# A change to a kernel

A Trainium2 kernel in Tile. Each change is traced through the code before it is run; then its result is given, and at the end why.

## The inputs

From the reference program:

~~~python
D_MODEL = 1024
BATCH = 1
SEQ = 1024
DEPTH = 1
CHUNK = 64
N_META = 16
D_MIX = D_MODEL
D_ATTN = D_MIX // 2
HEAD_DIM = 64
N_HEADS = D_ATTN // HEAD_DIM
D_POOL = D_MIX - D_ATTN
POOL_WINDOWS = (2, 4, 8, 16)
N_POOL_GROUPS = len(POOL_WINDOWS)
POOL_GROUP_DIM = D_POOL // N_POOL_GROUPS
D_IN = 3 * D_ATTN + N_HEADS + D_POOL
D_FF = ((8 * D_MODEL + 3 * 256 - 1) // (3 * 256)) * 256
Q_BLOCK = 128
EPS = 1e-6
kernel_name = "hymba_fox_poolformer_block"
_drawn_inputs = setup_inputs
def setup_inputs(seed: int = 0) -> dict:
    key = jax.random.key(seed)
    ks = jax.random.split(key, 16)
    x = jax.random.normal(ks[0], (BATCH, SEQ, D_MODEL), jnp.float32)
    meta_tokens = jax.random.normal(ks[1], (N_META, D_MODEL), jnp.float32)
    norm1_w = 1.0 + 0.05 * jax.random.normal(ks[2], (DEPTH, D_MODEL), jnp.float32)
    w_in = jax.random.normal(ks[3], (DEPTH, D_MODEL, D_IN), jnp.float32) * D_MODEL ** -0.5
    w_in = w_in.at[:, :, 3 * D_ATTN:3 * D_ATTN + N_HEADS].multiply(0.1)
    b_fgate = 2.0 + 2.0 * jax.random.uniform(ks[4], (DEPTH, N_HEADS), jnp.float32)
    q_norm_w = 1.0 + 0.05 * jax.random.normal(ks[5], (DEPTH, HEAD_DIM), jnp.float32)
    k_norm_w = 1.0 + 0.05 * jax.random.normal(ks[6], (DEPTH, HEAD_DIM), jnp.float32)
    w_pool = jax.random.normal(ks[7], (DEPTH, N_POOL_GROUPS, POOL_GROUP_DIM, POOL_GROUP_DIM),
                               jnp.float32) * POOL_GROUP_DIM ** -0.5
    pool_scale = 1.0 + 0.1 * jax.random.normal(ks[8], (DEPTH, D_POOL), jnp.float32)
    w_out = jax.random.normal(ks[9], (DEPTH, D_MIX, D_MODEL), jnp.float32) * D_MIX ** -0.5
    norm2_w = 1.0 + 0.05 * jax.random.normal(ks[10], (DEPTH, D_MODEL), jnp.float32)
    w_gate = jax.random.normal(ks[11], (DEPTH, D_MODEL, D_FF), jnp.float32) * D_MODEL ** -0.5
    w_up = jax.random.normal(ks[12], (DEPTH, D_MODEL, D_FF), jnp.float32) * D_MODEL ** -0.5
    w_down = jax.random.normal(ks[13], (DEPTH, D_FF, D_MODEL), jnp.float32) * D_FF ** -0.5
    return {"x": x, "meta_tokens": meta_tokens, "norm1_w": norm1_w, "w_in": w_in,
            "b_fgate": b_fgate, "q_norm_w": q_norm_w, "k_norm_w": k_norm_w,
            "w_pool": w_pool, "pool_scale": pool_scale, "w_out": w_out,
            "norm2_w": norm2_w, "w_gate": w_gate, "w_up": w_up, "w_down": w_down}
def setup_inputs(seed=0):
    import zlib
    import numpy as np
    out = dict(_drawn_inputs(seed))
    spreads = {}
    factors = {'q_norm_w': 6.835, 'k_norm_w': 6.639}
    for name, (base, spread) in spreads.items():
        noise = np.random.default_rng([zlib.crc32(name.encode()), seed]).standard_normal(out[name].shape)
        drawn = base * np.exp(spread * noise) if base else spread * noise
        out[name] = __import__('jax').numpy.asarray(drawn.astype(out[name].dtype))
    for name, factor in factors.items():
        out[name] = (out[name] * factor).astype(out[name].dtype)
    return out
~~~

## The kernel

This version passes the check below. Parts that the changes do not touch are left out, as marked.

~~~python
from contextlib import ExitStack
import concourse.bass as bass
import concourse.tile as tile
from concourse import mybir
from concourse._compat import with_exitstack
FT = mybir.dt.float32
FR = mybir.dt.float32r
AF = mybir.ActivationFunctionType
OP = mybir.AluOpType
AX = mybir.AxisListType
D = 1024
KT = D // 128
META = 16
SEQ = 1024
L = META + SEQ
NH = 8
HD = 64
NP = NH // 2
FF = 2816
NF = FF // 128
ST = 9
EPS = 1e-6
BIG = 1e30
CH3 = ((0, 348), (348, 346), (694, 346))
CHQ = ((16, 512), (528, 512))
FCH = 3
LA = 3
MAXN = {0: (2, 0, 0), 1: (0, 2, 2, 2, 2, 2, 2)}
SUBV = 2
MID = 1
AGE = 2
FILL = [0] * 8 + [14 / 40] * 8
@with_exitstack
def block_kernel(ctx, tc, hT, n1w, w_f, w_v, w_u, w_qk, b_f, qnw, knw, w_pool, pscale, w_out, n2w, w_g, w_up, w_d, outT):
    nc = tc.nc
    U = ctx.enter_context(tc.tile_pool(name="U", bufs=1))
    PSP = ctx.enter_context(tc.tile_pool(name="PSP", bufs=8, space=bass.MemoryType.PSUM))
    ctx.enter_context(tc.manual_schedule())
    NU, NHS, NAUX = 40, 12, 3
    cnt = [0]
    def nm(s):
        cnt[0] += 1
        return f"{s}_{cnt[0]}"
    def ut(cols, dt=FT, s="u"):
        return U.tile([128, cols], dt, tag="u", bufs=NU, padded_shape=None, name=nm(s))
    def hs(cols, dt=FT, s="h"):
        return U.tile([128, cols], dt, tag="hs", bufs=NHS, name=nm(s))
    def ps(s="ps"):
        return PSP.tile([128, 512], FT, tag="ps", name=nm(s))
    def const(shape, dt, s):
        return U.tile(shape, dt, name=s, bufs=1)
    def f(ap):
        return ap.bitcast(FT)
    mm = nc.tensor.matmul
    V, A, G = nc.vector, nc.scalar, nc.gpsimd
    def table(i):
        A.add_instruction(mybir.InstLoadActFuncSet(name=nc.get_next_instruction_name(), engine=mybir.EngineType.Activation,
                                                   act_func_set_id=i, ins=[], outs=[]))
# ... lines 59 to 61 left out
    G.affine_select(identf, onesf, pattern=[[1, 128]], compare_op=OP.is_equal, fill=0.0, base=0, channel_multiplier=-1)
    ident = const([128, 128], FR, "ident")
    V.tensor_copy(ident, identf)
    ones = const([128, 128], FR, "ones")
    V.tensor_copy(ones, onesf)
    tri = const([128, 128], FT, "tri")
    G.affine_select(tri, onesf, pattern=[[1, 128]], compare_op=OP.is_ge, fill=0.0, base=0, channel_multiplier=-1)
# ... lines 69 to 75 left out
    G.affine_select(maskf, maskf, pattern=[[1, 128]], compare_op=OP.is_ge, fill=-BIG, base=0, channel_multiplier=-1)
# ... lines 77 to 82 left out
    G.affine_select(sel, sel, pattern=[[1, 8]], compare_op=OP.is_equal, fill=0.0, base=0, channel_multiplier=-1)
# ... lines 84 to 87 left out
    n2 = const([128, KT], FT, "n2")
# ... lines 89 to 92 left out
    nc.sync.dma_start(n1, n1w)
    def split_w(stage, cols, mk, he, le):
        h, l = mk(cols, FR, "wh"), mk(cols, FR, "wl")
        if he is A:
            A.activation(h, stage, AF.Copy)
        else:
            he.tensor_copy(h, stage)
        le.tensor_tensor(l, stage, f(h), op=OP.subtract)
        return h, l
    def load(src, cols, mk, eng=None):
        t = mk(cols, FT, "wst")
        (eng or nc.sync).dma_start(t, src)
        return t
    def aux(cols, dt=FT, s="ax"):
        return U.tile([128, cols], dt, tag="aux", bufs=NAUX, name=nm(s))
    def rsqrt_newton(g, t, tmp, e1=None):
        (e1 or V).tensor_tensor(tmp, t, g, op=OP.mult)
        V.scalar_tensor_tensor(tmp, tmp, -0.5, g, op0=OP.mult, op1=OP.mult)
        V.scalar_tensor_tensor(g, tmp, 1.5, g, op0=OP.add, op1=OP.mult)
# ... lines 112 to 118 left out
    def prep_v(i):
        s = load(w_v[:, 2 * i:2 * i + 2, :].rearrange("p k f -> p (k f)"), 1024, aux)
        wv.append(split_w(s, 1024, ut, A, V))
# ... lines 122 to 124 left out
    def wk0_split(W):
        A.activation(wk0h[:, W], wk0s[:, W], AF.Copy)
        V.tensor_tensor(wk0l[:, W], wk0s[:, W], f(wk0h)[:, W], op=OP.subtract)
# ... lines 128 to 131 left out
    for k in range(KT):
        xs = ut(L, FT, "xs")
# ... lines 134 to 158 left out
        s0, s1 = k == 0, k == KT - 1
        W = slice(128 * k, 128 * k + 128)
# ... lines 161 to 175 left out
    V.tensor_scalar(kw, kw, 8.0, None, op0=OP.mult)
# ... lines 177 to 181 left out
    def v_mm(j):
        sz = min(128, L - 128 * j)
        T = slice(128 * j, 128 * j + sz)
        p = ps("v")
        for k in range(KT):
            vh, vl = wv[k // 2]
            W = slice(512 * (k % 2), 512 * (k % 2) + 512)
            mm(p[:sz], xh[k][:, T], vh[:, W], start=k == 0, stop=False)
            mm(p[:sz], xh[k][:, T], vl[:, W], start=False, stop=False)
            mm(p[:sz], xl[k][:, T], vh[:, W], start=False, stop=k == KT - 1)
        return p
    def v_evac(j, p):
        sz = min(128, L - 128 * j)
        A.activation(v32[j // 2][:sz, 512 * (j % 2):512 * (j % 2) + 512], p[:sz], AF.Copy, scale=rcol[:sz, j:j + 1])
# ... lines 196 to 211 left out
    A.activation(rcol, rcol, AF.Exp, scale=-0.5)
# ... lines 213 to 219 left out
    later = []
    def qk_evac(p, n, cols, w, out):
        h, l, s = hs(n, FR, "sqh"), hs(n, FR, "sql"), hs(n, FT, "sq")
        A.activation(h, p[:, :n], AF.Square)
        A.activation(s, p[:, :n], AF.Square)
        V.tensor_tensor(l, s, f(h), op=OP.subtract)
        def rest():
# ... lines 227 to 233 left out
            G.tensor_tensor(s2, t, g, op=OP.mult)
            def last():
                V.scalar_tensor_tensor(s2, s2, -0.5, g, op0=OP.mult, op1=OP.mult)
                V.scalar_tensor_tensor(g, s2, 1.5, g, op0=OP.add, op1=OP.mult)
                V.scalar_tensor_tensor(out, p[:, :n], w, g, op0=OP.mult, op1=OP.mult)
            later.append(last)
        later.append(rest)
    def run_later(now):
        for g in now:
            g()
# ... lines 244 to 251 left out
    KAT = []
# ... lines 253 to 265 left out
        V.tensor_scalar(mn, z, 0.0, None, op0=OP.min)
        V.scalar_tensor_tensor(d, mn, 2.0, z, op0=OP.mult, op1=OP.subtract)
        A.activation(d, d, AF.Exp)
        table(5)
        A.activation(d, d, AF.Ln, bias=1.0)
        table(6)
        lf = hs(72, FT, "lf")
        V.tensor_tensor(lf, mn, d, op=OP.subtract)
# ... lines 274 to 302 left out
    order = [("q", 0)] + [(c, i) for i in range(1, NP - 1) for c in "kq"]
    order += [("u", g) for g in (3, 2, 1, 0)] + [("k", NP - 1), ("q", NP - 1)]
    staged = []
    def load_w(x):
        c, i = order[x]
        return load((w_u[i] if c == "u" else w_qk[2 * i + (c == "k")]).rearrange("p k f -> p (k f)"), 1024, aux)
# ... lines 309 to 325 left out
    def proj_mm(w, o, n):
        wh, wl = w
        p = ps("pj")
        for k in range(KT):
            W = slice(128 * k, 128 * k + 128)
            mm(p[:, :n], wh[:, W], xh[k][:, o:o + n], start=k == 0, stop=False)
            mm(p[:, :n], wl[:, W], xh[k][:, o:o + n], start=False, stop=False)
            mm(p[:, :n], wh[:, W], xl[k][:, o:o + n], start=False, stop=k == KT - 1)
        return p
    pooled, late_u, psplit = [None] * 4, [], {}
    def pool(g, u):
        src = u
        for i in range(g + 1):
            w = 1 << i
            lo = 2 * w - 1
            dst = ut(L, FT, "uw")
            G.tensor_tensor(dst[:, lo:], src[:, lo:], src[:, lo - w:L - w], op=OP.add)
            src = dst
        pooled[g] = u[:, META:]
        def last():
            V.scalar_tensor_tensor(pooled[g], src[:, META:], 1.0 / (2 << g), pooled[g], op0=OP.mult, op1=OP.subtract)
        late_u.append(last)
    v_evac(ST - 1, vp)
    for x, (c, i) in enumerate(order):
# ... lines 350 to 356 left out
        if x + 1 == len(order):
# ... lines 358 to 360 left out
            for k in range(KT):
                W = slice(128 * k, 128 * k + 128)
# ... lines 363 to 395 left out
    def pool_map(g):
        ph, pl = psplit[g]
        h, l = ut(SEQ, FR, "mph"), ut(SEQ, FR, "mpl")
        W = slice(128 * g, 128 * g + 128)
        for b in range(2):
            S = slice(512 * b, 512 * b + 512)
# ... lines 402 to 408 left out
    h2 = [None] * KT
    mixa = []
    def out_mm(mix, w, half):
        p = ps("o")
        S = slice(512 * half, 512 * half + 512)
        n = len(mix)
        for k, (h, l) in enumerate(mix):
            W = slice(128 * k, 128 * k + 128)
            mm(p, w[0][:, W], h[:, S], start=k == 0, stop=False)
            mm(p, w[1][:, W], h[:, S], start=False, stop=False)
            mm(p, w[0][:, W], l[:, S], start=False, stop=k == n - 1)
        return p
    fill_q = []
    split_done = []
    jobs = []
    def out_load(x):
        mix_of, ks, m, first = jobs[x]
        n = 128 * sum(k1 - k0 for k0, k1 in ks)
        s, o = (hs if n <= 512 else aux)(n, FT, "wos"), 0
        for k0, k1 in ks:
            nc.sync.dma_start(s[:, o:o + 128 * (k1 - k0)], w_out[m, :, k0:k1, :].rearrange("p k f -> p (k f)"))
            o += 128 * (k1 - k0)
        if first:
            h2[m] = ut(SEQ, FT, "h2")
            nc.sync.dma_start(h2[m], hT[:, m, META:])
        return s
    def out_split(s):
        n = s.shape[1]
        if n > 512:
            return split_w(s, n, aux, A, G)
        t = aux(2 * n, FR, "wo")
        h, l = t[:, :n], t[:, n:]
        A.activation(h, s, AF.Copy)
        G.tensor_tensor(l, s, f(h), op=OP.subtract)
        return h, l
    wo = {}
    def fill(n):
        while n and fill_q and fill_q[0][0] <= len(split_done):
            fill_q.pop(0)[1]()
            n -= 1
    def out_job(x, b, p=None):
        mix_of, ks, m, first = jobs[x]
# ... lines 451 to 456 left out
        S = slice(512 * b, 512 * b + 512)
        V.tensor_tensor(h2[m][:, S], p, h2[m][:, S], op=OP.add)
        if b == 1:
            wo.pop(x)
            if x + 1 < len(jobs):
                wo[x + 1] = out_split(wo[x + 1])
    def out_fill(need, mix_of, ks, ms, first):
        for m in ms:
            x = len(jobs)
            jobs.append((mix_of, ks, m, first))
            fill_q.extend([(need, lambda x=x: out_job(x, 0)), (need, lambda x=x: out_job(x, 1))])
# ... lines 468 to 477 left out
    SE = V
    def stack(h):
        q, k = q32[h // 2], k32[h // 2]
        dma = nc.sync.dma_start
        T, B = slice(0, 64), slice(64, 128)
        R, O = (T, B) if h % 2 == 0 else (B, T)
        t = []
        def start():
            t.extend([ut(SEQ, FR, "Q1"), ut(SEQ, FR, "Q2"), ut(L, FR, "K1"), ut(L, FR, "K2")])
            dma(f(t[1])[64:66], f(KAT[0])[4 * h + 2:4 * h + 4, :SEQ])
            dma(f(t[3])[64:68], f(KAT[0])[4 * h:4 * h + 4])
        def kc(o, n):
            C = slice(o, o + n)
            A.activation(t[2][R, C], k[R, C], AF.Copy)
            dma(f(t[3])[T, C], f(t[2])[R, C])
            if h % 2:
                dma(f(t[2])[T, C], f(t[2])[B, C])
        def qc(o, n):
            C = slice(o, o + n)
            A.activation(t[0][R, C], q[R, C], AF.Copy)
            dma(f(t[0])[O, C], f(t[0])[R, C])
        def ql(o, n):
            C = slice(o, o + n)
            SE.tensor_tensor(t[1][T, C], q[R, C], f(t[0])[R, C], op=OP.subtract)
        def kl(o, n):
            C = slice(o, o + n)
            SE.tensor_tensor(t[2][B, C], k[R, C], f(t[2])[R, C], op=OP.subtract)
            if o:
                heads[h] = tuple(t)
        bg.extend([start, lambda: kc(0, 520), lambda: kc(520, 520), lambda: qc(0, 512), lambda: qc(512, 512),
                   lambda: ql(0, 512), lambda: kl(0, 520), lambda: ql(512, 512), lambda: kl(520, 520)])
    def vsplit(h):
        for j, a, e in ((0, 0, 2), (2, 0, 2), (4, 0, 1), (5, 1, 2), (6, 0, 2), (8, 0, 1)):
            def piece(j=j, a=a, e=e):
                sz = min(128, L - 128 * j)
                src = v32[j // 2].rearrange("p (a c) -> p a c", c=512)[:sz, a:e, 64 * h:64 * h + 64]
                t, J = vhb[h % 2][j // 5], slice(j % 5, j % 5 + e - a)
                A.activation(t[:sz, J, 0:64], src, AF.Copy)
                G.tensor_tensor(t[:sz, J, 128:192], src, f(t)[:sz, J, 0:64], op=OP.subtract)
            bg.append(piece)
    bg = []
    def background(n):
        while n and bg:
            bg.pop(0)()
            n -= 1
    mparts = {}
    def mx_steps(h, b):
        Q1, Q2, K1, K2 = heads[h]
        mp = U.tile([128, 4, 3], FT, tag="mp", bufs=3, name=nm("mp"))
# ... lines 527 to 529 left out
        for a in range(4):
            i = 4 * b + a
            T = slice(128 * i, 128 * i + 128)
# ... lines 533 to 536 left out
            for c, n in enumerate(sizes):
                def step(T=T, o=o, n=n, a=a, c=c, last=c == nch - 1):
                    p = ps("s")
                    mm(p[:, :n], Q1[:, T], K1[:, o:o + n], start=True, stop=False)
                    mm(p[:, :n], Q2[0:66, T], K2[0:66, o:o + n], start=False, stop=True)
                    if last:
                        V.tensor_tensor_reduce(p[:, :n], p[:, :n], maskB[:, 512 - n:], 1.0, -3e38, OP.add, OP.max,
                                               accum_out=mp[:, a, c:c + 1])
                    else:
                        V.tensor_reduce(mp[:, a, c:c + 1], p[:, :n], op=OP.max, axis=AX.X)
# ... lines 547 to 550 left out
    def mt(h, b):
        Q2 = heads[h][1]
        mc = Mc[mcount[0] % 2]
        mcount[0] += 1
        mx = U.tile([128, 4], FT, tag="mx", bufs=3, name=nm("mx"))
        V.tensor_reduce(mx, mparts[h, b], op=OP.max, axis=AX.X)
        V.tensor_scalar(mc[:, :, 66:67], mx[:, :, None], -1.0, None, op0=OP.mult)
        V.scalar_tensor_tensor(mc[:, :, 67:68], mx[:, :, None], -1.0, f(mc)[:, :, 66:67], op0=OP.mult, op1=OP.subtract)
        def fin():
            p = ps("mt")
            for a in range(4):
                nc.tensor.transpose(p.bitcast(FR)[:68, 128 * a:128 * a + 128], mc[:, a, :], ident)
            A.activation(Q2[64:68, 512 * b:512 * b + 512], p[64:68], AF.Copy)
        return fin
    a32 = {}
    def sp_steps(h, b):
# ... lines 567 to 570 left out
        def cols_of(j):
            lo = 128 * j - META - 512 * b
            return lo, max(lo, 0)
        def front(js, g):
            p = ps("st")
# ... lines 576 to 578 left out
            for j in js:
# ... lines 580 to 582 left out
                T, F = slice(128 * j, 128 * j + sz), slice(512 * b + c0, 512 * b + 512)
# ... lines 584 to 597 left out
        def mid(g, sub):
            ph, pl, p32 = g["ph"], hs(512, FR, "pl"), g["p32"]
            g["P"] = ph, pl
            for sz, o0, o1 in g["parts"]:
                sub.tensor_tensor(pl[:sz, o0:o1], p32[:sz, o0:o1], f(ph)[:sz, o0:o1], op=OP.subtract)
# ... lines 603 to 618 left out
        def end_a():
            pv = state["pv"]
            r = state["r"] = ut(512, FT, "r")
            A.activation(r[Dn], pv[Dn], AF.Ln)
            A.activation(r[Dn], r[Dn], AF.Exp, scale=-1.0)
        def end_b():
            pv, r = state["pv"], state["r"]
            if h % 2 == 0 and b == 0:
                a32[h // 2] = ut(SEQ, FT, "a32")
            V.tensor_tensor(pv[Dn], pv[Dn], r[Dn], op=OP.mult)
            V.scalar_tensor_tensor(r[N], pv[Dn], 2.0, r[Dn], op0=OP.subtract, op1=OP.mult)
            E = slice(64 * (h % 2), 64 * (h % 2) + 64)
            V.scalar_tensor_tensor(a32[h // 2][E, 512 * b:512 * b + 512], pv[N], -1.0, r[N], op0=OP.mult, op1=OP.mult)
            if h % 2 and b:
                mh, ml = ut(SEQ, FR, "mh"), ut(SEQ, FR, "ml")
                mixa.append((mh, ml))
                for S in (slice(0, 512), slice(512, 1024)):
                    def piece(S=S):
                        A.activation(mh[:, S], a32[h // 2][:, S], AF.Copy)
                        G.tensor_tensor(ml[:, S], a32[h // 2][:, S], f(mh)[:, S], op=OP.subtract)
                    bg.append(piece)
                bg.extend([lambda: None] * 6 + [lambda: split_done.append(h)])
        groups = ((0,), (1,), (2, 3, 4)) if b == 0 else ((0,), (1,), (2,), (3,), (4,), (5,), (6, 7, 8))
        out = []
        for x, js in enumerate(groups):
            g = {}
            out.append((lambda js=js, g=g: front(js, g), lambda sub, g=g: mid(g, sub), lambda js=js, g=g: back(js, g),
                        (end_a, end_b) if x == len(groups) - 1 else None))
        return out
    units = [(h, b) for h in range(NH) for b in range(2)]
    out_fill(0, lambda: mixp, ((4, 8),), range(0, 8), True)
    wo0 = out_load(0)
    out_fill(2, lambda: mixa[0:2], ((0, 2),), range(0, 8), False)
# ... lines 652 to 667 left out
    for _ in range(7):
# ... lines 669 to 671 left out
    for s in mx_steps(*units[0]):
        s()
        background(2)
    fin = mt(*units[0])
    fill(2)
    fin()
    ahead = units[1:]
    mq, fins, ready = [], [], {units[0]}
    step, share = 0, 0.0
    def max_next(k):
        while k:
            if not mq:
                if not ahead or ahead[0][0] not in heads:
                    return
                u = ahead.pop(0)
                mq.extend((u, x) for x in mx_steps(*u))
            u, x = mq.pop(0)
            x()
            if not mq:
                fins.append((u, mt(*u), step))
            k -= 1
    for _ in range(5):
# ... lines 694 to 696 left out
    def finish(age):
        while fins and fins[0][2] <= step - age:
            u, g, _ = fins.pop(0)
            g()
            ready.add(u)
    behind, mids, ends = [], [], []
    def drain(to):
        while len(behind) > to:
            g, e = behind.pop(0)
            for m in mids:
                m(V)
            mids.clear()
            g()
            if e:
                e[0]()
                ends.append(e[1])
    for n, (h, b) in enumerate(units):
        while (h, b) not in ready:
            if any(u == (h, b) for u, _, _ in fins):
                finish(0)
            else:
                max_next(1)
        if b == 0 and 0 < h < NH - 1:
            stack(h + 1)
        if b == 1 and h + 1 < NH:
            background(99)
            vsplit(h + 1)
        for x, (front, mid, back, end) in enumerate(sp_steps(h, b)):
            step += 1
            finish(AGE)
# ... lines 727 to 746 left out
    while behind:
        drain(len(behind) - 1)
        fill(1)
    for e in ends:
        e()
    background(99)
    hwh, hwl = [], []
    acc2 = None
    wst = {}
    def gu_prep(ft, up):
        s = load((w_up if up else w_g)[ft].rearrange("p k f -> p (k f)"), 1024, aux)
        return split_w(s, 1024, ut, A, G)
    def c_prep(m):
        s = hs(256, FT, "wos")
        nc.sync.dma_start(s, w_out[m, :, 2:4, :].rearrange("p k f -> p (k f)"))
        return split_w(s, 256, hs, A, V)
    wst[0, 0], wst[0, 1] = gu_prep(0, 0), gu_prep(0, 1)
    fill(99)
    g0 = [[ps("gu") for b in range(2)] for u in range(2)]
    def gu0_mm(k):
        W = slice(128 * k, 128 * k + 128)
        for u in range(2):
            wh, wl = wst[0, u]
            for b in range(2):
                S = slice(512 * b, 512 * b + 512)
                p = g0[u][b]
                mm(p, wh[:, W], hwh[k][:, S], start=k == 0, stop=False)
                mm(p, wl[:, W], hwh[k][:, S], start=False, stop=False)
                mm(p, wh[:, W], hwl[k][:, S], start=False, stop=k == KT - 1)
    wc = c_prep(0)
    for m in range(KT):
        wn = c_prep(m + 1) if m + 1 < KT else None
        h, l = ut(SEQ, FR, "hwh"), ut(SEQ, FR, "hwl")
        sq = ut(SEQ, FT, "sq2")
        for b in range(2):
            p = out_mm(mixa[2:4], wc, b)
            S = slice(512 * b, 512 * b + 512)
            V.tensor_tensor(h2[m][:, S], p, h2[m][:, S], op=OP.add)
            A.activation(h[:, S], h2[m][:, S], AF.Copy, scale=n2[:, m:m + 1])
            V.scalar_tensor_tensor(l[:, S], h2[m][:, S], n2[:, m:m + 1], f(h)[:, S], op0=OP.mult, op1=OP.subtract)
            A.activation(sq[:, S], h2[m][:, S], AF.Square)
        if m == 0:
            acc2 = sq
        else:
            G.tensor_tensor(acc2, acc2, sq, op=OP.add)
        hwh.append(h)
        hwl.append(l)
        if m >= 2:
            gu0_mm(m - 2)
        wc = wn
    wst[1, 0] = gu_prep(1, 0)
    gu0_mm(KT - 2)
    gu0_mm(KT - 1)
    r2 = ut(SEQ, FT, "r2")
    def norm2():
        ah, al = split_w(acc2, SEQ, ut, A, V)
        t, g = ut(SEQ, FT, "t2"), r2
        for b in range(2):
            S = slice(512 * b, 512 * b + 512)
            p = ps("n2")
            mm(p, ones, ah[:, S], start=True, stop=False)
            mm(p, ones, al[:, S], start=False, stop=True)
            V.tensor_scalar(t[:, S], p, 1.0 / D, EPS, op0=OP.mult, op1=OP.add)
        A.activation(g, t, AF.Ln)
        A.activation(g, g, AF.Exp, scale=-0.5)
        tmp = ut(SEQ, FT, "tm2")
        rsqrt_newton(g, t, tmp)
    def gu_mm(w, b):
        wh, wl = w
        S = slice(512 * b, 512 * b + 512)
        p = ps("gu")
        for k in range(KT):
            W = slice(128 * k, 128 * k + 128)
            mm(p, wh[:, W], hwh[k][:, S], start=k == 0, stop=False)
            mm(p, wl[:, W], hwh[k][:, S], start=False, stop=False)
            mm(p, wh[:, W], hwl[k][:, S], start=False, stop=k == KT - 1)
        return p
    hid = {}
    def gate_evac(ft, pg):
        ts = []
        for b in range(2):
            S = slice(512 * b, 512 * b + 512)
            t = hs(512, FT, "t1")
            V.tensor_tensor(t, pg[b], r2[:, S], op=OP.mult)
            A.activation(t, t, AF.Silu)
            G.tensor_tensor(t, t, r2[:, S], op=OP.mult)
            ts.append(t)
        return ts
    def up_evac(ft, pu, ts):
        h, l = ut(SEQ, FR, "hh"), ut(SEQ, FR, "hl")
        for b in range(2):
            S = slice(512 * b, 512 * b + 512)
            t = ts[b]
            V.tensor_tensor(t, pu[b], t, op=OP.mult)
            A.activation(h[:, S], t, AF.Copy)
            V.tensor_tensor(l[:, S], t, f(h)[:, S], op=OP.subtract)
        hid[ft] = (h, l)
    def prep_d(fs, m):
        n = 128 * len(fs)
        s = load(w_d[m, :, fs[0]:fs[-1] + 1, :].rearrange("p k f -> p (k f)"), n, hs)
        return split_w(s, n, hs, A, G)
    wd = {}
    def down(fs, last):
        def part(m, b, p, xs):
            S = slice(512 * b, 512 * b + 512)
            w = wd[fs[0], m]
            for x in xs:
                W = slice(128 * x, 128 * x + 128)
                h, l = hid[fs[x]]
                mm(p, w[0][:, W], h[:, S], start=x == 0, stop=False)
                mm(p, w[1][:, W], h[:, S], start=False, stop=False)
                mm(p, w[0][:, W], l[:, S], start=False, stop=x == len(fs) - 1)
        n = len(fs)
        held = {}
        for m in range(KT):
            for d in range(0, 2):
                if m + d < KT and (fs[0], m + d) not in wd:
                    wd[fs[0], m + d] = prep_d(fs, m + d)
            if last and m == 0:
                for b in range(2):
                    held[0, b] = ps("d")
                    part(0, b, held[0, b], range(n - 1))
                for b in range(2):
                    held[1, b] = ps("d")
                    part(1, b, held[1, b], range(n - 1))
            for b in range(2):
                S = slice(512 * b, 512 * b + 512)
                p = held.pop((m, b), None)
                if p is None:
                    p = ps("d")
                    part(m, b, p, range(n))
                else:
                    part(m, b, p, range(n - 1, n))
                V.tensor_tensor(h2[m][:, S], p, h2[m][:, S], op=OP.add)
                if last:
                    A.dma_start(outT[m][:, S], h2[m][:, S])
            wd.pop((fs[0], m))
        for ft in fs:
            hid.pop(ft)
    chunks = [list(range(i, i + FCH)) for i in range(0, NF - FCH - 1, FCH)]
    chunks.append(list(range(chunks[-1][-1] + 1, NF)))
    wst[1, 1] = gu_prep(1, 1)
    pg1 = [gu_mm(wst[1, 0], b) for b in range(2)]
    wst[2, 0] = gu_prep(2, 0)
    norm2()
    up_evac(0, g0[1], gate_evac(0, g0[0]))
    ci = 0
    for ft in range(1, NF):
        pg = pg1 if ft == 1 else [gu_mm(wst[ft, 0], b) for b in range(2)]
        if 1 < ft < NF - 1:
            wst[ft + 1, 0] = gu_prep(ft + 1, 0)
        ts = gate_evac(ft, pg)
        down_now = ci < len(chunks) and ft == chunks[ci][-1] + 1
        pu = [gu_mm(wst[ft, 1], b) for b in range(2)]
        if ft + 1 < NF:
            wst[ft + 1, 1] = gu_prep(ft + 1, 1)
        if down_now or ft == NF - 1:
            wd[chunks[ci][0], 0] = prep_d(chunks[ci], 0)
        up_evac(ft, pu, ts)
        if down_now:
            down(chunks[ci], ci == len(chunks) - 1)
            ci += 1
    while ci < len(chunks):
        down(chunks[ci], ci == len(chunks) - 1)
        ci += 1
def kernel(**inputs):
    import numpy as np
    import concourse.bacc as _bacc
    from concourse.bass_utils import run_bass_kernel_spmd as _run
    a = {k: np.asarray(v) for k, v in inputs.items()}
    def cols(w, n):
        return w.reshape(-1, 128, n, 128).transpose(2, 1, 0, 3)
    hT = np.concatenate([a["meta_tokens"], a["x"][0]], axis=0).T.reshape(KT, 128, L).transpose(1, 0, 2)
    w_in = a["w_in"][0]
    q, k = cols(w_in[:, 0:512], 4), cols(w_in[:, 512:1024], 4)
    w_qk = np.stack([q, k], axis=1).reshape(8, 128, KT, 128)
    arrays = {
        "hT": hT,
        "n1w": a["norm1_w"][0].reshape(KT, 128).T,
        "w_f": w_in[:, 1536:1544].reshape(KT, 128, NH).transpose(1, 0, 2),
        "w_v": w_in[:, 1024:1536].reshape(KT, 128, 512).transpose(1, 0, 2),
        "w_u": cols(w_in[:, 1544:2056], 4),
        "w_qk": w_qk,
        "b_f": a["b_fgate"][0],
        "qnw": a["q_norm_w"][0].reshape(HD, 1),
        "knw": a["k_norm_w"][0].reshape(HD, 1),
        "w_pool": a["w_pool"][0].transpose(1, 0, 2),
        "pscale": a["pool_scale"][0].reshape(4, 128).T,
        "w_out": cols(a["w_out"][0], KT),
        "n2w": a["norm2_w"][0].reshape(KT, 128).T,
        "w_g": cols(a["w_gate"][0], NF),
        "w_up": cols(a["w_up"][0], NF),
        "w_d": cols(a["w_down"][0], KT),
    }
    nc = _bacc.Bacc("TRN2", target_bir_lowering=False, num_devices=1)
    feed, args = {}, []
    for name, x in arrays.items():
        x = np.ascontiguousarray(x)
        feed[f"in_{name}"] = x
        args.append(nc.dram_tensor(f"in_{name}", x.shape, mybir.dt.from_np(x.dtype), kind="ExternalInput").ap())
    args.append(nc.dram_tensor("outT", (KT, 128, SEQ), FT, kind="ExternalOutput").ap())
    with tile.TileContext(nc) as tc:
        block_kernel(tc, *args)
    r = _run(nc, [feed], core_ids=[0])
    out = r.results[0]["outT"].reshape(D, SEQ)
    return np.ascontiguousarray(out.T)[None]
~~~

## The check

Each version is built for the chip and then run in the instruction-level simulator with its race detector on. The run must end, and the outputs must be finite and agree with the reference within bounds. A version can fail by a data race, a semaphore race, a deadlock, NaN or inf, wrong values, a read of memory that it has not written, or a refusal by the build. The simulator fills memory that was never written with NaN and refuses most reads of bytes that still belong to an earlier tile. Tile gives a tile its slot at its first write; tiles of one tag take their slots in the order in which the code first writes them, while other ready work may be reordered; a deadlock over slots is found when the kernel is built.

## Change 1, to the kernel above

~~~diff
--- before.py
+++ after.py
@@ -23,7 +23,11 @@
 BIG = 1e30
 CH3 = ((0, 348), (348, 346), (694, 346))
 CHQ = ((16, 512), (528, 512))
-FCH = 3
+PRE = 2
+RA, LW = 8, 3
+TL = (2, 3)
+NKEEP = 16
+LL, LS = 4, 2
 LA = 3
 MAXN = {0: (2, 0, 0), 1: (0, 2, 2, 2, 2, 2, 2)}
 SUBV = 2
@@ -34,6 +38,7 @@
 def block_kernel(ctx, tc, hT, n1w, w_f, w_v, w_u, w_qk, b_f, qnw, knw, w_pool, pscale, w_out, n2w, w_g, w_up, w_d, outT):
     nc = tc.nc
     U = ctx.enter_context(tc.tile_pool(name="U", bufs=1))
+    DR = ctx.enter_context(tc.tile_pool(name="DR", bufs=1, space=bass.MemoryType.DRAM))
     PSP = ctx.enter_context(tc.tile_pool(name="PSP", bufs=8, space=bass.MemoryType.PSUM))
     ctx.enter_context(tc.manual_schedule())
     NU, NHS, NAUX = 40, 12, 3
@@ -629,15 +634,15 @@
             V.scalar_tensor_tensor(r[N], pv[Dn], 2.0, r[Dn], op0=OP.subtract, op1=OP.mult)
             E = slice(64 * (h % 2), 64 * (h % 2) + 64)
             V.scalar_tensor_tensor(a32[h // 2][E, 512 * b:512 * b + 512], pv[N], -1.0, r[N], op0=OP.mult, op1=OP.mult)
-            if h % 2 and b:
-                mh, ml = ut(SEQ, FR, "mh"), ut(SEQ, FR, "ml")
-                mixa.append((mh, ml))
-                for S in (slice(0, 512), slice(512, 1024)):
-                    def piece(S=S):
-                        A.activation(mh[:, S], a32[h // 2][:, S], AF.Copy)
-                        G.tensor_tensor(ml[:, S], a32[h // 2][:, S], f(mh)[:, S], op=OP.subtract)
-                    bg.append(piece)
-                bg.extend([lambda: None] * 6 + [lambda: split_done.append(h)])
+            if h % 2:
+                if b == 0:
+                    mixa.append((ut(SEQ, FR, "mh"), ut(SEQ, FR, "ml")))
+                mh, ml = mixa[h // 2]
+                S = slice(512 * b, 512 * b + 512)
+                def piece():
+                    A.activation(mh[:, S], a32[h // 2][:, S], AF.Copy)
+                    (V if h == NH - 1 else G).tensor_tensor(ml[:, S], a32[h // 2][:, S], f(mh)[:, S], op=OP.subtract)
+                bg.extend([piece] + [lambda: None] * 6 + [lambda: split_done.append(h)])
         groups = ((0,), (1,), (2, 3, 4)) if b == 0 else ((0,), (1,), (2,), (3,), (4,), (5,), (6, 7, 8))
         out = []
         for x, js in enumerate(groups):
@@ -648,7 +653,7 @@
     units = [(h, b) for h in range(NH) for b in range(2)]
     out_fill(0, lambda: mixp, ((4, 8),), range(0, 8), True)
     wo0 = out_load(0)
-    out_fill(2, lambda: mixa[0:2], ((0, 2),), range(0, 8), False)
+    out_fill(4, lambda: mixa[0:2], ((0, 2),), range(0, 8), False)
     wo[0] = out_split(wo0)
     wo[1] = out_load(1)
     for g in (3, 2):
@@ -675,6 +680,69 @@
     fin = mt(*units[0])
     fill(2)
     fin()
+    acc = [None, None]
+    wc = []
+    def wc_prep(i):
+        s = hs(512, FT, "wos")
+        nc.sync.dma_start(s.rearrange("p (m c) -> p m c", m=2), w_out[2 * i:2 * i + 2, :, 2:4, :].rearrange("m p k f -> p m (k f)"))
+        t = ut(1024, FR, "wc")
+        A.activation(t[:, :512], s, AF.Copy)
+        G.tensor_tensor(t[:, 512:], s, f(t)[:, :512], op=OP.subtract)
+        for m in range(2):
+            wc.append((t[:, 256 * m:256 * m + 256], t[:, 512 + 256 * m:768 + 256 * m]))
+    def c_job(m, b):
+        p = out_mm(mixa[2:4], wc[m], b)
+        S = slice(512 * b, 512 * b + 512)
+        V.tensor_tensor(h2[m][:, S], p, h2[m][:, S], op=OP.add)
+        nc.sync.dma_start(h2d[m][:, S], h2[m][:, S])
+        sq = hs(512, FT, "sq2")
+        A.activation(sq, h2[m][:, S], AF.Square)
+        if m == 0:
+            acc[b] = sq
+        else:
+            G.tensor_tensor(acc[b], acc[b], sq, op=OP.add)
+    h2d = [DR.tile([128, SEQ], FT, name=f"h2d{m}") for m in range(KT)]
+    r2 = [None, None]
+    comb = {}
+    def norm2(b):
+        st = {}
+        def n_a():
+            st["a"] = split_w(acc[b], 512, hs, A, V)
+        def n_b():
+            ah, al = st["a"]
+            p, st["t"] = ps("n2"), hs(512, FT, "t2")
+            mm(p, ones, ah, start=True, stop=False)
+            mm(p, ones, al, start=False, stop=True)
+            V.tensor_scalar(st["t"], p, 1.0 / D, EPS, op0=OP.mult, op1=OP.add)
+        def n_c():
+            r2[b] = hs(512, FT, "r2")
+            A.activation(r2[b], st["t"], AF.Ln)
+            A.activation(r2[b], r2[b], AF.Exp, scale=-0.5)
+        def n_d():
+            rsqrt_newton(r2[b], st["t"], hs(512, FT, "tm2"))
+        return [n_a, n_b, n_c, n_d]
+    def x_half(k, b, e):
+        S = slice(512 * b, 512 * b + 512)
+        e.scalar_tensor_tensor(h2[k][:, S], h2[k][:, S], n2[:, k:k + 1], r2[b], op0=OP.mult, op1=OP.mult)
+    def x_split(name, k, src, e):
+        c = ut(1024, FR, "cb")
+        comb.setdefault(name, [None] * 4)[k] = c
+        A.activation(c[:, :512], src, AF.Copy)
+        e.tensor_tensor(c[:, 512:], src, f(c)[:, :512], op=OP.subtract)
+    def x_first():
+        out = []
+        for k in range(KT):
+            def piece(k=k):
+                x_half(k, 0, V)
+                x_split("B11" if k < 4 else "B21", k % 4, h2[k][:, :512], V)
+            out.append(piece)
+        return out
+    fill_q.extend([(7, lambda m=m: c_job(m, 0)) for m in range(KT)])
+    def first_half():
+        for g in norm2(0):
+            bg.extend([g, lambda: None, lambda: None])
+        bg.extend(x_first())
+    fill_q.append((7, first_half))
     ahead = units[1:]
     mq, fins, ready = [], [], {units[0]}
     step, share = 0, 0.0
@@ -718,6 +786,8 @@
                 max_next(1)
         if b == 0 and 0 < h < NH - 1:
             stack(h + 1)
+        if (h, b) == (NH - 1, 0):
+            bg.extend([lambda i=i: wc_prep(i) for i in range(4)])
         if b == 1 and h + 1 < NH:
             background(99)
             vsplit(h + 1)
@@ -750,165 +820,221 @@
     for e in ends:
         e()
     background(99)
-    hwh, hwl = [], []
-    acc2 = None
-    wst = {}
-    def gu_prep(ft, up):
-        s = load((w_up if up else w_g)[ft].rearrange("p k f -> p (k f)"), 1024, aux)
-        return split_w(s, 1024, ut, A, G)
-    def c_prep(m):
-        s = hs(256, FT, "wos")
-        nc.sync.dma_start(s, w_out[m, :, 2:4, :].rearrange("p k f -> p (k f)"))
-        return split_w(s, 256, hs, A, V)
-    wst[0, 0], wst[0, 1] = gu_prep(0, 0), gu_prep(0, 1)
     fill(99)
-    g0 = [[ps("gu") for b in range(2)] for u in range(2)]
-    def gu0_mm(k):
-        W = slice(128 * k, 128 * k + 128)
+    hidd = [DR.tile([128, SEQ], FT, name=f"hidd{i}") for i in range(NF)]
+    NPR = NF // 2
+    SEQ7 = (1, 2, 6, 7, 5, 3, 4)
+    BOF = {1: "B11", 2: "B21", 3: "B22", 4: "T4", 5: "T1", 6: "T2", 7: "T3"}
+    stream = []
+    for j in (1, 2):
+        stream += [(0, 0, j), (0, 1, j)]
+    for i in range(1, PRE):
+        for j in (1, 2):
+            stream += [(i, 0, j), (i, 1, j)]
+    for j in SEQ7[2:]:
+        stream += [(0, 0, j), (0, 1, j)]
+    for i in range(1, NPR):
         for u in range(2):
-            wh, wl = wst[0, u]
+            stream += [(i, u, j) for j in SEQ7 if i >= PRE or j > 2]
+    plan = ((list(range(NF)), TL[0]), (list(range(NF - TL[0], NF)) + list(range(NF - TL[0])), TL[1]))
+    DROP = range(NKEEP, NF - TL[0])
+    dseq = [(r, ft) for r in range(2) for ft in plan[r][0]]
+    hid, wd, hraw, wraw = {}, {}, {}, {}
+    dnext = [0, 0]
+    def d_ahead(x):
+        while dnext[0] < len(dseq) and dnext[0] <= x + LL:
+            r, ft = dseq[dnext[0]]
+            wraw[r, ft] = load(w_d[ft, :, 512 * r:512 * r + 512], 512, hs)
+            if r == 0 or ft in DROP:
+                hraw[r, ft] = load(hidd[ft], SEQ, aux)
+            dnext[0] += 1
+        while dnext[1] < len(dseq) and dnext[1] <= x + LS:
+            r, ft = dseq[dnext[1]]
+            if (r, ft) in hraw:
+                hid[ft] = split_w(hraw.pop((r, ft)), SEQ, ut, A, V)
+            s, t = wraw.pop((r, ft)), ut(1024, FR, "wd")
+            A.activation(t[:, :512], s, AF.Copy)
+            G.tensor_tensor(t[:, 512:], s, f(t)[:, :512], op=OP.subtract)
+            wd[r, ft] = t
+            dnext[1] += 1
+    ws, gate, waiting = {}, {}, []
+    WE, UE, XE = (V, V, G), G, (V, G, V, G)
+    def w_raw(i, u):
+        src = (w_up if u else w_g)[i].rearrange("p a k f -> p (a k f)")
+        d = ws[i, u] = {"raw": [load(src[:, 1024 * a:1024 * a + 1024], 1024, ut) for a in range(2)], "s": {}}
+        r = d["raw"]
+        d["A"] = {11: r[0][:, :512], 12: r[0][:, 512:], 21: r[1][:, :512], 22: r[1][:, 512:]}
+    def w_prep(x):
+        i, u, j = stream[x]
+        d = ws[i, u]
+        B = d["A"]
+        E = WE[x % len(WE)]
+        if j == 6:
+            d["sa"], d["sb"] = aux(1024, FT, "sa"), aux(1024, FT, "sb")
+            B["s1"], B["s2"], B["s3"], B["s4"] = d["sa"][:, :512], d["sa"][:, 512:], d["sb"][:, :512], d["sb"][:, 512:]
+            G.tensor_tensor(B["s1"], B[21], B[22], op=OP.add)
+            G.tensor_tensor(B["s2"], B["s1"], B[11], op=OP.subtract)
+        if j == 7:
+            G.tensor_tensor(B["s3"], B[11], B[21], op=OP.subtract)
+        if j == 3:
+            G.tensor_tensor(B["s4"], B[12], B["s2"], op=OP.subtract)
+        src = B[{1: 11, 2: 12, 6: "s2", 7: "s3", 5: "s1", 3: "s4", 4: 22}[j]]
+        t = ut(1024, FR, "ws")
+        A.activation(t[:, :512], src, AF.Copy)
+        E.tensor_tensor(t[:, 512:], src, f(t)[:, :512], op=OP.subtract)
+        d["s"][j] = t
+    def product(x):
+        i, u, j = stream[x]
+        w, p = ws[i, u]["s"].pop(j), ps("gu")
+        for k in range(4):
+            W, Wl = slice(128 * k, 128 * k + 128), slice(512 + 128 * k, 640 + 128 * k)
+            c = comb[BOF[j]][k]
+            mm(p, w[:, W], c[:, :512], start=k == 0, stop=False)
+            mm(p, w[:, Wl], c[:, :512], start=False, stop=False)
+            mm(p, w[:, W], c[:, 512:], start=False, stop=k == 3)
+        return p
+    def block(i, u, a, b, t):
+        if u == 0:
+            A.activation(t, t, AF.Silu)
+            gate[i, a, b] = t
+            return
+        UE.tensor_tensor(t, t, gate.pop((i, a, b)), op=OP.mult)
+        waiting.append((2 * i + a, b, t))
+    def stores():
+        for ft, b, t in waiting:
+            A.dma_start(hidd[ft][:, 512 * b:512 * b + 512], t)
+        waiting.clear()
+    def evac(x, p):
+        i, u, j = stream[x]
+        d = ws[i, u]
+        def tt(out, other):
+            V.tensor_tensor(out, p, other, op=OP.add)
+        if j == 1:
+            d["x"] = hs(512, FT, "ex")
+            A.activation(d["x"], p, AF.Copy)
+        elif j == 2:
+            t = hs(512, FT, "e11")
+            tt(t, d["x"])
+            block(i, u, 0, 0, t)
+        elif j == 6:
+            tt(d["x"], d["x"])
+        elif j == 7:
+            d["u3"] = hs(512, FT, "eu3")
+            tt(d["u3"], d["x"])
+        elif j == 5:
+            t = hs(512, FT, "e22")
+            tt(t, d["u3"])
+            tt(d["x"], d["x"])
+            block(i, u, 1, 1, t)
+        elif j == 3:
+            tt(d["x"], d["x"])
+            block(i, u, 0, 1, d["x"])
+        else:
+            tt(d["u3"], d["u3"])
+            block(i, u, 1, 0, d["u3"])
+            ws.pop((i, u))
+    raws = []
+    for e in stream:
+        if e[:2] not in raws:
+            raws.append(e[:2])
+    first = {e: next(x for x, y in enumerate(stream) if y[:2] == e) for e in raws}
+    done_prep = [0]
+    def w_ahead(x):
+        while raws and first[raws[0]] <= x + RA:
+            w_raw(*raws.pop(0))
+        while done_prep[0] < len(stream) and done_prep[0] <= x + LW:
+            w_prep(done_prep[0])
+            done_prep[0] += 1
+    T2s = []
+    def x_second():
+        lo, hi = slice(0, 512), slice(512, 1024)
+        out = []
+        for k in range(4):
+            a, c = h2[k], h2[k + 4]
+            def p1(k=k):
+                x_half(k, 1, V)
+                x_half(k + 4, 1, V)
+            def p2(k=k, a=a, c=c):
+                V.tensor_tensor(a[:, lo], a[:, hi], a[:, lo], op=OP.subtract)
+                T2s.append(hs(512, FT, "T2"))
+                V.tensor_tensor(T2s[k], c[:, hi], a[:, lo], op=OP.subtract)
+            def p3(k=k, a=a, c=c):
+                x_split("T2", k, T2s[k], V)
+                G.tensor_tensor(a[:, hi], c[:, hi], a[:, hi], op=OP.subtract)
+                G.tensor_tensor(c[:, lo], c[:, lo], T2s[k], op=OP.subtract)
+            out += [("T2", p1), ("T2", p2), ("T2", p3)]
+        for i, (name, o, S) in enumerate((("T3", 0, hi), ("T1", 0, lo), ("B22", 4, hi), ("T4", 4, lo))):
+            for k in range(4):
+                out.append((name, lambda k=k, o=o, S=S, name=name: x_split(name, k, h2[k + o][:, S], XE[k])))
+        return out
+    w_ahead(0)
+    for m in range(KT):
+        c_job(m, 1)
+        background(3)
+    background(99)
+    nq = norm2(1)
+    nq.pop(0)()
+    xq = x_second()
+    late = []
+    for x, e in enumerate(stream):
+        while xq and any(name == BOF[e[2]] for name, _ in xq):
+            while nq:
+                nq.pop(0)()
+            xq.pop(0)[1]()
+        w_ahead(x)
+        p = product(x)
+        for g in late:
+            g()
+        late.clear()
+        if len(waiting) > 1 or x > len(stream) - 3:
+            stores()
+        evac(x, p)
+        if nq:
+            nq.pop(0)()
+        else:
+            for _ in range(3):
+                if xq:
+                    xq.pop(0)[1]()
+        if x == len(stream) - 5:
+            d_ahead(0)
+    stores()
+    for r in range(2):
+        order, tl = plan[r]
+        pb = {(m, b): ps("d") for m in range(4) for b in range(2)}
+        def part(fs, m, b):
+            S = slice(512 * b, 512 * b + 512)
+            for ft in fs:
+                (h, l), w = hid[ft], wd[r, ft]
+                W, Wl = slice(128 * m, 128 * m + 128), slice(512 + 128 * m, 640 + 128 * m)
+                s0, s1 = ft == order[0], ft == order[-1]
+                mm(pb[m, b], w[:, W], h[:, S], start=s0, stop=False)
+                mm(pb[m, b], w[:, Wl], h[:, S], start=False, stop=False)
+                mm(pb[m, b], w[:, W], l[:, S], start=False, stop=s1)
+        def leave(ft):
+            wd.pop((r, ft))
+            if r or ft in DROP:
+                hid.pop(ft)
+        n = len(order)
+        for x in range(n - tl):
+            d_ahead(n * r + x)
+            for m in range(4):
+                for b in range(2):
+                    part(order[x:x + 1], m, b)
+            leave(order[x])
+        d_ahead(n * r + n - 1)
+        res = {}
+        for m in range(4):
             for b in range(2):
-                S = slice(512 * b, 512 * b + 512)
-                p = g0[u][b]
-                mm(p, wh[:, W], hwh[k][:, S], start=k == 0, stop=False)
-                mm(p, wl[:, W], hwh[k][:, S], start=False, stop=False)
-                mm(p, wh[:, W], hwl[k][:, S], start=False, stop=k == KT - 1)
-    wc = c_prep(0)
-    for m in range(KT):
-        wn = c_prep(m + 1) if m + 1 < KT else None
-        h, l = ut(SEQ, FR, "hwh"), ut(SEQ, FR, "hwl")
-        sq = ut(SEQ, FT, "sq2")
-        for b in range(2):
-            p = out_mm(mixa[2:4], wc, b)
-            S = slice(512 * b, 512 * b + 512)
-            V.tensor_tensor(h2[m][:, S], p, h2[m][:, S], op=OP.add)
-            A.activation(h[:, S], h2[m][:, S], AF.Copy, scale=n2[:, m:m + 1])
-            V.scalar_tensor_tensor(l[:, S], h2[m][:, S], n2[:, m:m + 1], f(h)[:, S], op0=OP.mult, op1=OP.subtract)
-            A.activation(sq[:, S], h2[m][:, S], AF.Square)
-        if m == 0:
-            acc2 = sq
-        else:
-            G.tensor_tensor(acc2, acc2, sq, op=OP.add)
-        hwh.append(h)
-        hwl.append(l)
-        if m >= 2:
-            gu0_mm(m - 2)
-        wc = wn
-    wst[1, 0] = gu_prep(1, 0)
-    gu0_mm(KT - 2)
-    gu0_mm(KT - 1)
-    r2 = ut(SEQ, FT, "r2")
-    def norm2():
-        ah, al = split_w(acc2, SEQ, ut, A, V)
-        t, g = ut(SEQ, FT, "t2"), r2
-        for b in range(2):
-            S = slice(512 * b, 512 * b + 512)
-            p = ps("n2")
-            mm(p, ones, ah[:, S], start=True, stop=False)
-            mm(p, ones, al[:, S], start=False, stop=True)
-            V.tensor_scalar(t[:, S], p, 1.0 / D, EPS, op0=OP.mult, op1=OP.add)
-        A.activation(g, t, AF.Ln)
-        A.activation(g, g, AF.Exp, scale=-0.5)
-        tmp = ut(SEQ, FT, "tm2")
-        rsqrt_newton(g, t, tmp)
-    def gu_mm(w, b):
-        wh, wl = w
-        S = slice(512 * b, 512 * b + 512)
-        p = ps("gu")
-        for k in range(KT):
-            W = slice(128 * k, 128 * k + 128)
-            mm(p, wh[:, W], hwh[k][:, S], start=k == 0, stop=False)
-            mm(p, wl[:, W], hwh[k][:, S], start=False, stop=False)
-            mm(p, wh[:, W], hwl[k][:, S], start=False, stop=k == KT - 1)
-        return p
-    hid = {}
-    def gate_evac(ft, pg):
-        ts = []
-        for b in range(2):
-            S = slice(512 * b, 512 * b + 512)
-            t = hs(512, FT, "t1")
-            V.tensor_tensor(t, pg[b], r2[:, S], op=OP.mult)
-            A.activation(t, t, AF.Silu)
-            G.tensor_tensor(t, t, r2[:, S], op=OP.mult)
-            ts.append(t)
-        return ts
-    def up_evac(ft, pu, ts):
-        h, l = ut(SEQ, FR, "hh"), ut(SEQ, FR, "hl")
-        for b in range(2):
-            S = slice(512 * b, 512 * b + 512)
-            t = ts[b]
-            V.tensor_tensor(t, pu[b], t, op=OP.mult)
-            A.activation(h[:, S], t, AF.Copy)
-            V.tensor_tensor(l[:, S], t, f(h)[:, S], op=OP.subtract)
-        hid[ft] = (h, l)
-    def prep_d(fs, m):
-        n = 128 * len(fs)
-        s = load(w_d[m, :, fs[0]:fs[-1] + 1, :].rearrange("p k f -> p (k f)"), n, hs)
-        return split_w(s, n, hs, A, G)
-    wd = {}
-    def down(fs, last):
-        def part(m, b, p, xs):
-            S = slice(512 * b, 512 * b + 512)
-            w = wd[fs[0], m]
-            for x in xs:
-                W = slice(128 * x, 128 * x + 128)
-                h, l = hid[fs[x]]
-                mm(p, w[0][:, W], h[:, S], start=x == 0, stop=False)
-                mm(p, w[1][:, W], h[:, S], start=False, stop=False)
-                mm(p, w[0][:, W], l[:, S], start=False, stop=x == len(fs) - 1)
-        n = len(fs)
-        held = {}
-        for m in range(KT):
-            for d in range(0, 2):
-                if m + d < KT and (fs[0], m + d) not in wd:
-                    wd[fs[0], m + d] = prep_d(fs, m + d)
-            if last and m == 0:
-                for b in range(2):
-                    held[0, b] = ps("d")
-                    part(0, b, held[0, b], range(n - 1))
-                for b in range(2):
-                    held[1, b] = ps("d")
-                    part(1, b, held[1, b], range(n - 1))
+                res[m, b] = t = hs(512, FT, "res")
+                nc.sync.dma_start(t, h2d[4 * r + m][:, 512 * b:512 * b + 512])
+        for m in range(4):
             for b in range(2):
-                S = slice(512 * b, 512 * b + 512)
-                p = held.pop((m, b), None)
-                if p is None:
-                    p = ps("d")
-                    part(m, b, p, range(n))
-                else:
-                    part(m, b, p, range(n - 1, n))
-                V.tensor_tensor(h2[m][:, S], p, h2[m][:, S], op=OP.add)
-                if last:
-                    A.dma_start(outT[m][:, S], h2[m][:, S])
-            wd.pop((fs[0], m))
-        for ft in fs:
-            hid.pop(ft)
-    chunks = [list(range(i, i + FCH)) for i in range(0, NF - FCH - 1, FCH)]
-    chunks.append(list(range(chunks[-1][-1] + 1, NF)))
-    wst[1, 1] = gu_prep(1, 1)
-    pg1 = [gu_mm(wst[1, 0], b) for b in range(2)]
-    wst[2, 0] = gu_prep(2, 0)
-    norm2()
-    up_evac(0, g0[1], gate_evac(0, g0[0]))
-    ci = 0
-    for ft in range(1, NF):
-        pg = pg1 if ft == 1 else [gu_mm(wst[ft, 0], b) for b in range(2)]
-        if 1 < ft < NF - 1:
-            wst[ft + 1, 0] = gu_prep(ft + 1, 0)
-        ts = gate_evac(ft, pg)
-        down_now = ci < len(chunks) and ft == chunks[ci][-1] + 1
-        pu = [gu_mm(wst[ft, 1], b) for b in range(2)]
-        if ft + 1 < NF:
-            wst[ft + 1, 1] = gu_prep(ft + 1, 1)
-        if down_now or ft == NF - 1:
-            wd[chunks[ci][0], 0] = prep_d(chunks[ci], 0)
-        up_evac(ft, pu, ts)
-        if down_now:
-            down(chunks[ci], ci == len(chunks) - 1)
-            ci += 1
-    while ci < len(chunks):
-        down(chunks[ci], ci == len(chunks) - 1)
-        ci += 1
+                part(order[n - tl:], m, b)
+                t = res.pop((m, b))
+                V.tensor_tensor(t, pb[m, b], t, op=OP.add)
+                A.dma_start(outT[4 * r + m][:, 512 * b:512 * b + 512], t)
+        for ft in order[n - tl:]:
+            leave(ft)
 def kernel(**inputs):
     import numpy as np
     import concourse.bacc as _bacc
@@ -916,6 +1042,8 @@
     a = {k: np.asarray(v) for k, v in inputs.items()}
     def cols(w, n):
         return w.reshape(-1, 128, n, 128).transpose(2, 1, 0, 3)
+    def pairs(w):
+        return w.reshape(2, 4, 128, NF // 2, 2, 128).transpose(3, 2, 4, 0, 1, 5).reshape(NF // 2, 128, 4, 4, 128)
     hT = np.concatenate([a["meta_tokens"], a["x"][0]], axis=0).T.reshape(KT, 128, L).transpose(1, 0, 2)
     w_in = a["w_in"][0]
     q, k = cols(w_in[:, 0:512], 4), cols(w_in[:, 512:1024], 4)
@@ -934,9 +1062,9 @@
         "pscale": a["pool_scale"][0].reshape(4, 128).T,
         "w_out": cols(a["w_out"][0], KT),
         "n2w": a["norm2_w"][0].reshape(KT, 128).T,
-        "w_g": cols(a["w_gate"][0], NF),
-        "w_up": cols(a["w_up"][0], NF),
-        "w_d": cols(a["w_down"][0], KT),
+        "w_g": pairs(a["w_gate"][0]),
+        "w_up": pairs(a["w_up"][0]),
+        "w_d": a["w_down"][0].reshape(NF, 128, D),
     }
     nc = _bacc.Bacc("TRN2", target_bir_lowering=False, num_devices=1)
     feed, args = {}, []
~~~

### Trace

1. The hunks in order.
 - Constants: `FCH` goes; `PRE`, `RA`, `LW`, `TL`, `NKEEP`, `LL`, `LS` come.
 - A DRAM pool `DR` is added. `NU, NHS, NAUX = 40, 12, 3` stays as context.
 - `end_b`: `mh`/`ml` are split per half; the `split_done` count and the fill threshold change from 2 to 4.
 - New `wc_prep`, `c_job`, `norm2(b)`, `x_half`, `x_split`, `x_first` use tags `u` and `hs`, PSUM tag `ps`, and DRAM `h2d`.
 - The unit loop queues `wc_prep` at (7, 0).
 - The old MLP is replaced by a seven-product scheme over pairs of FF blocks. It uses `w_raw` (tag `u`), `w_prep` (tags `aux`, `u`), `product`, `evac` (tag `hs`), the `hidd` spill, and a down stage with eight PSUM accumulators.
 - The host adds `pairs` and reshapes `w_d`.

2. Does `split_done` still guard the right tiles? Each odd head appends once per half. Heads 1 and 3 give 4 entries, and `out_fill(4, ...)` reads `mixa[0:2]`. `c_job(m, 0)` needs 7, which is heads 1, 3, 5 and the first half of 7; it reads only columns 0:512. Each call of `end_b` has its own `S`, `mh`, `ml`, so the closures hold. The weights `wc` are queued at the start of (7, 0), before that head's pieces in `bg`. The count closes at `bg.extend([piece] + ...)`.

3. Host layout. `pairs` reshapes to (K half, 4, 128, 11, 2, 128) and transposes to (pair, partition, block, K half, k, column). `r[0][:, :512]` is then block 0 with K half 0, named 11; `r[0][:, 512:]` is 12; `r[1]` gives 21 and 22. This agrees with `d["A"]`. `w_d` as (22, 128, 1024) suits `w_d[ft, :, 512 * r:...]`, where columns 128·m select the output block 4r+m.

4. Is the algebra right? Weights: s1 = A21+A22, s2 = s1−A11, s3 = A11−A21, s4 = A12−s2. Activations: T1 = B12−B11, T2 = B22−T1, T3 = B22−B12, and the `T4` slot holds B21−T2. `evac` forms C11 = P1+P2, U2 = P1+P6, U3 = U2+P7, C22 = U3+P5, U4 = U2+P5, C12 = U4+P3, C21 = U3+P4. The reversed sign in T4 makes the last one an addition. Values agree with the seven-product identity.

5. In-place writes of `h2` in `x_second`. `p2` overwrites `a[:, lo]` with T1 after B11 was split by `x_first`. `p3` overwrites `a[:, hi]` after T1 has been formed, and `c[:, lo]` after B21 was split. The unnormalised residual has already left through `nc.sync.dma_start(h2d[m][:, S], ...)`, and Tile tracks these accesses. This closes.

6. Operand legality. `G.tensor_tensor` in `w_prep`, `block`, `x_second` and `wc_prep` names SBUF tiles only. PSUM operands go to `V` (`tt`, `c_job`, norm, final add), one PSUM input each, or to `A` for the copy in `evac`. The Trainium skill's PSUM page forbids GpSimd there, and no added line puts it there. Each matmul output is 512 fp32, one bank. The down stage holds 4·2 = 8 accumulators against `bufs=8`, each with its own start and stop.

7. Slots of tag `u` in the stream. Long-lived `comb` tiles are 7·4 = 28. Around x = 10 the live set is 24 `comb` tiles (T4 not yet), 4 `h2`, 8 raw tiles (four weights, two each) and 3 waiting splits: 39. At x = 11 one more split makes 40 and `s4` frees `r[0]` of (0, 0). It fits in `NU = 40`, with no margin. In a later unit: 28 + 4 raws + about 5 splits = 37.

8. Slots of tag `hs`. For the interleaved pair 0 and the started pair 1: four `ex`, two `eu3`, one gate and up to two waiting results give about 9 of 12. For i ≥ 2: four gates plus `x`, `e11`, `u3`, `e22` and a waiting tile, also under 12. `stores()` clears the waiting list.

9. Slots of tag `aux` in `w_prep`. Could the interleaving of gate and up for pair 0 need more than three? The head of the stream is:
 - index 0–3: (0,0,1), (0,1,1), (0,0,2), (0,1,2);
 - index 4–7: the same for pair 1, since `PRE = 2`;
 - index 8, 9: (0,0,6), (0,1,6);
 - 10, 11: j = 7; 12, 13: j = 5; 14, 15: j = 3; 16, 17: j = 4.
 The tile calls are `d["sa"], d["sb"] = aux(1024, FT, "sa"), aux(1024, FT, "sb")`, but the slot comes at first write. The writes in code order are:
 - prep 8: `s1` of (0,0), so sa00 takes slot 1;
 - prep 9: `s1` of (0,1), so sa01 takes slot 2;
 - prep 10: `s3` of (0,0), so sb00 takes slot 3;
 - prep 11: `s3` of (0,1), so sb01 needs a fourth slot.

10. When is one of the three released? sa00 holds `s1`, read by the split of prep 12 (j = 5), and `s2`, read by `G.tensor_tensor(B["s4"], B[12], B["s2"], ...)` in prep 14. sa01 has the same reads in preps 13 and 15. sb00 receives `s4` in prep 14, and the split of prep 14 reads it. Every last reader therefore stands after prep 11.

11. Can reordering save it? Prep 11's split tile `t` is tag `u`, and its first write is `A.activation(t[:, :512], src, AF.Copy)` with `src` = `s3` of sb01, which has no slot. Tiles of tag `u` are first written in code order, so the tiles of preps 12, 13 and 14 cannot be written before that of prep 11. Prep 12's split is a needed reader of sa00, prep 13's of sa01, prep 14's of sb00. The early `s4` operation alone frees nothing, because the splits are still owed. The cycle is: sb01 waits for a slot, the slot waits for split 12, 13 or 14, those wait for split 11, and split 11 waits for sb01.

12. Could an earlier `aux` tile be miscounted, or the pair's second `sb` share a slot? Earlier aux users can only take slots away. `ws[i, u]` is separate per u, so the four tiles are distinct. For i ≥ 1 the units run one after another and need two at a time, which fits three. Only the interleaved pair 0 exceeds it. This cycle follows from constants alone, independent of timing.

13. Down-stage look-ahead. `d_ahead(0)` writes five `hraw` loads in `aux` before the splits of entries 0 to 2. The fourth load waits for the split of entry 0, whose own inputs precede it on the sync queue. That forms no cycle.

14. The left-out bodies (`out_job`, `front`, `back`, `mx_steps`) do not touch preps 8–15. Weighing: algebra, layout, engine choice and DRAM spill hold, and tag `u` just fits. The four `aux` tiles of pair 0 against `NAUX = 3` form a closed wait on every schedule. The forecast is that the build finds the slot deadlock.

Verdict before the run: it deadlocks (chance of passing: 5 in 100).

### Result

The version deadlocked.

~~~text
DeadlockException: Deadlock detected!
Tile sb_1078_5199 (needed by I-5260, InstTensorTensor from kernel.py::878) is waiting for a slot of tag 'aux' of pool 'U' (bufs=3); all of that tag's slots are held by sa_1070_5166, sa_1077_5198, sb_1071_5167.
If the tiles on a line above must be live at the same time, raise bufs= for their tag or give some of them another tag.
  line 1076, in kernel: with tile.TileContext(nc) as tc:
~~~

## Trying a fix

Steps 9 to 11 found it: `sb_1078_5199`, needed by I-5260, is the up weight's `sb`; holders `sa_1070_5166`, `sa_1077_5198` and `sb_1071_5167` fill bufs=3. Instead of a fourth slot, `s3` can overwrite spent block 11, and `s4` spent `s2`, so `sb` goes.

~~~diff
--- before.py
+++ after.py
@@ -869,8 +869,10 @@
         d = ws[i, u]
         B = d["A"]
+        if j == 6:
+            B["A2"] = None
         E = WE[x % len(WE)]
         if j == 6:
-            d["sa"], d["sb"] = aux(1024, FT, "sa"), aux(1024, FT, "sb")
-            B["s1"], B["s2"], B["s3"], B["s4"] = d["sa"][:, :512], d["sa"][:, 512:], d["sb"][:, :512], d["sb"][:, 512:]
+            d["sa"] = aux(1024, FT, "sa")
+            B["s1"], B["s2"], B["s3"], B["s4"] = d["sa"][:, :512], d["sa"][:, 512:], B[11], B["A2"]
             G.tensor_tensor(B["s1"], B[21], B[22], op=OP.add)
             G.tensor_tensor(B["s2"], B["s1"], B[11], op=OP.subtract)
@@ -878,4 +880,5 @@
             G.tensor_tensor(B["s3"], B[11], B[21], op=OP.subtract)
         if j == 3:
+            B["s4"] = B["s2"]
             G.tensor_tensor(B["s4"], B[12], B["s2"], op=OP.subtract)
         src = B[{1: 11, 2: 12, 6: "s2", 7: "s3", 5: "s1", 3: "s4", 4: 22}[j]]
~~~

Pair 0 now writes two `aux` tiles against three slots, and later units one each. Block 11 was split at j = 1 and read for `s2` at j = 6 before `s3` lands on it; `s2` was split before `s4` replaces it. `r[0]` keeps its last reader, so tag `u` stays within 40. The remaining risk is the down stage: its look-ahead asks for five `aux` loads and briefly 41 `u` tiles, but the tiles it waits for can be released independently. Chance of passing: 80 in 100.

The patched version passed the check.

The run confirms that the `aux` cycle is gone and that the look-ahead of the down stage builds; the patched version was not run on a chip. The patch cures the fault: the seven products remain and no slot is added. It gives up `s2` and block 11 once they are spent. The None that `B["A2"]` puts into `B["s4"]` is idle, since j = 3 sets `B["s4"]` before any read. No other printed place needs mending.

## Why change 1 failed

By the check's text, Tile gives a slot at the first write, and tiles of one tag are first written in code order. A wait for a slot is therefore fatal when every holder has a reader that must itself wait for the waiting write, here through the order of tag `u`. Before the change, `gu_prep` took one `aux` tile, and the `split_w` that followed at once was its last reader, so the slot came free without any later unit.

On a chip. The build stops while the instructions are being ordered, so no program exists and nothing reaches a chip.

The trace in hindsight. The forecast of the trace was right. Steps 9 to 11 decided it, and they hold. Step 7 is loose in "about 5 splits = 37": `LW` = 3 leaves entries x to x+3, so four splits, and 28 + 4 + 4 = 36. Its other sum, 24 + 4 + 8 with three or four splits, recounts to 39 and 40. The stop during the build left the algebra, the `hs` count and the down stage unproved for the failing version. The patched version passed with the same sums, with s3 and s4 written in other places and the other lines kept.

To carry over. When a change interleaves two units that each take scratch tiles of one tag, count the tiles first written before the first release across both units against `bufs`, and check whether each release that could free a slot must itself wait for the write that has none, for example through its data, through the order of first writes of any tag, or, under `manual_schedule`, through the written order of its engine.
